# Earlier start for the first modulation columns and the first weight split, and finer pieces for the final scaling and the output stores

A Trainium2 kernel in raw Bass, reviewed for correctness before it was run.

## The reference

~~~python
import jax, jax.numpy as jnp
from jax import lax
import numpy as np
D_MODEL = 2048
BATCH = 1
SEQ = 256
DEPTH = 1
CHUNK = 64
EPS = 1e-6
POOL_WIDTH = 1024
POOL_WINDOWS = (2, 4, 8, 16)
N_POOL_GROUPS = 4
POOL_GROUP = POOL_WIDTH // N_POOL_GROUPS
N_Q_HEADS = 16
N_KV_HEADS = 4
HEAD_DIM = 64
ATTN_WIDTH = N_Q_HEADS * HEAD_DIM
KV_WIDTH = N_KV_HEADS * HEAD_DIM
WINDOW = 128
WINDOW_CHUNKS = WINDOW // CHUNK
CONV_WIDTH = 1024
CONV_KERNEL = 31
N_BRANCHES = 3
IN_SPLITS = (POOL_WIDTH, POOL_WIDTH, ATTN_WIDTH, KV_WIDTH, KV_WIDTH, ATTN_WIDTH,
             CONV_WIDTH, CONV_WIDTH, CONV_WIDTH, N_BRANCHES * D_MODEL)
IN_WIDTH = 2 * POOL_WIDTH + 2 * ATTN_WIDTH + 2 * KV_WIDTH + 3 * CONV_WIDTH + N_BRANCHES * D_MODEL
kernel_name = "hybrid_pool_swa_conformer_parallel"
def rms_norm(x, g):
    xf = x.astype(jnp.float32)
    y = xf * lax.rsqrt(jnp.mean(xf * xf, axis=-1, keepdims=True) + EPS)
    return y.astype(x.dtype) * g
def layer_norm(x, g, b):
    xf = x.astype(jnp.float32)
    mu = jnp.mean(xf, axis=-1, keepdims=True)
    var = jnp.mean(jnp.square(xf - mu), axis=-1, keepdims=True)
    return ((xf - mu) * lax.rsqrt(var + EPS)).astype(x.dtype) * g + b
def multiscale_pool(u, pool_w, pool_scale):
    B, S, _ = u.shape
    ug = u.astype(jnp.float32).reshape(B, S, N_POOL_GROUPS, POOL_GROUP)
    cs = jnp.cumsum(ug, axis=1)
    t = jnp.arange(S)
    means = []
    for gi, w in enumerate(POOL_WINDOWS):
        c_g = cs[:, :, gi]
        prev = jnp.pad(c_g, ((0, 0), (w, 0), (0, 0)))[:, :S]
        cnt = jnp.minimum(t + 1, w).astype(jnp.float32)[None, :, None]
        means.append((c_g - prev) / cnt)
    mixed = (jnp.stack(means, axis=2) - ug).astype(u.dtype)
    y = jnp.einsum('bsgc,gcd->bsgd', mixed, pool_w)
    return y.reshape(B, S, POOL_WIDTH) * pool_scale
def window_attention(q, k, v, sink):
    B, S = q.shape[:2]
    nc = S // CHUNK
    grp = N_Q_HEADS // N_KV_HEADS
    qc = q.reshape(B, nc, CHUNK, N_KV_HEADS, grp, HEAD_DIM)
    pad = WINDOW_CHUNKS * CHUNK
    def band(t):
        tp = jnp.pad(t, ((0, 0), (pad, 0), (0, 0), (0, 0)))
        tp = tp.reshape(B, nc + WINDOW_CHUNKS, CHUNK, N_KV_HEADS, HEAD_DIM)
        return jnp.concatenate([tp[:, i:i + nc] for i in range(WINDOW_CHUNKS + 1)], axis=2)
    kb, vb = band(k), band(v)
    s = jnp.einsum('bnqhgd,bnkhd->bnhgqk', qc, kb).astype(jnp.float32) * (HEAD_DIM ** -0.5)
    n_keys = (WINDOW_CHUNKS + 1) * CHUNK
    key_chunk = jnp.arange(nc)[:, None] - WINDOW_CHUNKS + jnp.arange(n_keys)[None, :] // CHUNK
    valid = (key_chunk >= 0)[None, :, None, None, None, :]
    s = jnp.where(valid, s, -jnp.inf)
    sk = sink.astype(jnp.float32).reshape(1, 1, N_KV_HEADS, grp, 1, 1)
    m = jnp.maximum(jnp.max(s, axis=-1, keepdims=True), sk)
    p = jnp.exp(s - m)
    denom = jnp.sum(p, axis=-1, keepdims=True) + jnp.exp(sk - m)
    p = (p / denom).astype(v.dtype)
    o = jnp.einsum('bnhgqk,bnkhd->bnqhgd', p, vb)
    return o.reshape(B, S, ATTN_WIDTH)
def conformer_conv(a, b, dw, dw_b, ln_g, ln_b, pw):
    g = a * jax.nn.sigmoid(b)
    gp = jnp.pad(g, ((0, 0), (CONV_KERNEL - 1, 0), (0, 0)))
    y = lax.conv_general_dilated(gp, dw[:, None, :], window_strides=(1,), padding='VALID',
                                 dimension_numbers=('NWC', 'WIO', 'NWC'),
                                 feature_group_count=CONV_WIDTH) + dw_b
    y = jax.nn.silu(layer_norm(y, ln_g, ln_b))
    return y @ pw
def setup_inputs(seed: int = 0) -> dict:
    key = jax.random.key(seed)
    ks = jax.random.split(key, 20)
    f32 = jnp.float32
    def nrm(k, shape, scale):
        return jax.random.normal(k, shape, f32) * scale
    L, D = DEPTH, D_MODEL
    return {
        "x": nrm(ks[0], (BATCH, SEQ, D), 1.0),
        "c": nrm(ks[1], (BATCH, D), 1.0),
        "norm_g": 1.0 + nrm(ks[2], (L, D), 0.05),
        "w_ada": nrm(ks[3], (L, D, 3 * D), 0.5 * D ** -0.5),
        "b_ada": nrm(ks[4], (L, 3 * D), 0.01),
        "w_in": nrm(ks[5], (L, D, IN_WIDTH), D ** -0.5),
        "pool_w": nrm(ks[6], (L, N_POOL_GROUPS, POOL_GROUP, POOL_GROUP), POOL_GROUP ** -0.5),
        "pool_scale": 1.0 + nrm(ks[7], (L, POOL_WIDTH), 0.1),
        "attn_sink": nrm(ks[8], (L, N_Q_HEADS), 1.0),
        "conv_dw": nrm(ks[9], (L, CONV_KERNEL, CONV_WIDTH), CONV_KERNEL ** -0.5),
        "conv_dw_b": nrm(ks[10], (L, CONV_WIDTH), 0.01),
        "conv_ln_g": 1.0 + nrm(ks[11], (L, CONV_WIDTH), 0.05),
        "conv_ln_b": nrm(ks[12], (L, CONV_WIDTH), 0.01),
        "conv_pw": nrm(ks[13], (L, CONV_WIDTH, CONV_WIDTH), CONV_WIDTH ** -0.5),
        "w_branch_pool": nrm(ks[14], (L, POOL_WIDTH, D), POOL_WIDTH ** -0.5),
        "w_branch_attn": nrm(ks[15], (L, ATTN_WIDTH, D), ATTN_WIDTH ** -0.5),
        "w_branch_conv": nrm(ks[16], (L, CONV_WIDTH, D), CONV_WIDTH ** -0.5),
        "w_out": nrm(ks[17], (L, D, D), D ** -0.5),
        "final_g": 1.0 + nrm(ks[18], (D,), 0.05),
    }
def reference(x, c, norm_g, w_ada, b_ada, w_in, pool_w, pool_scale, attn_sink, conv_dw, conv_dw_b,
              conv_ln_g, conv_ln_b, conv_pw, w_branch_pool, w_branch_attn, w_branch_conv, w_out,
              final_g):
    B, S, _ = x.shape
    split_idx = np.cumsum(IN_SPLITS)[:-1].tolist()
    c_act = jax.nn.silu(c)
    for l in range(DEPTH):
        mod = c_act @ w_ada[l] + b_ada[l]
        shift, scale, gate = jnp.split(mod, 3, axis=-1)
        h = rms_norm(x, norm_g[l]) * (1 + scale[:, None]) + shift[:, None]
        proj = h @ w_in[l]
        pool_u, pool_z, q, k, v, attn_z, conv_a, conv_b, conv_z, gates = jnp.split(proj, split_idx, axis=-1)
        y_pool = multiscale_pool(pool_u, pool_w[l], pool_scale[l]) * jax.nn.silu(pool_z)
        y_attn = window_attention(q.reshape(B, S, N_Q_HEADS, HEAD_DIM),
                                  k.reshape(B, S, N_KV_HEADS, HEAD_DIM),
                                  v.reshape(B, S, N_KV_HEADS, HEAD_DIM),
                                  attn_sink[l]) * jax.nn.silu(attn_z)
        y_conv = conformer_conv(conv_a, conv_b, conv_dw[l], conv_dw_b[l], conv_ln_g[l], conv_ln_b[l],
                                conv_pw[l]) * jax.nn.silu(conv_z)
        g_pool, g_attn, g_conv = jnp.split(jax.nn.sigmoid(gates), 3, axis=-1)
        merged = (g_pool * (y_pool @ w_branch_pool[l])
                  + g_attn * (y_attn @ w_branch_attn[l])
                  + g_conv * (y_conv @ w_branch_conv[l]))
        x = x + gate[:, None] * (merged @ w_out[l])
    return rms_norm(x, final_g)
_drawn_inputs = setup_inputs
def setup_inputs(seed=0):
    import zlib
    import numpy as np
    out = dict(_drawn_inputs(seed))
    spreads = {}
    factors = {'norm_g': 6.072,
     'b_ada': 8.0,
     'pool_scale': 5.814,
     'attn_sink': 8.0,
     'conv_dw_b': 64.0,
     'conv_ln_g': 49.522,
     'conv_ln_b': 200.0}
    for name, (base, spread) in spreads.items():
        noise = np.random.default_rng([zlib.crc32(name.encode()), seed]).standard_normal(out[name].shape)
        drawn = base * np.exp(spread * noise) if base else spread * noise
        out[name] = __import__('jax').numpy.asarray(drawn.astype(out[name].dtype))
    for name, factor in factors.items():
        out[name] = (out[name] * factor).astype(out[name].dtype)
    return out
~~~

## The kernel before

This version passed the check below.

Parts that the change does not touch are left out, as marked.

~~~python
import concourse.bass as bass
from concourse import mybir
from contextlib import ExitStack
P = 128
D_MODEL, SEQ = 2048, 256
TH = SEQ // P
KT = D_MODEL // P
COLS = 512
PK = 4
RING = 4
EPS = 1e-6
BRANCH = 1024
BT = BRANCH // P
TAPS = 31
HEADS, KV_HEADS, HEAD_DIM = 16, 4, 64
GROUP = HEADS // KV_HEADS
CHUNK = 64
WINDOWS = (2, 4, 8, 16)
PAD = 16
SLOT = TAPS - 1 + SEQ
COL_POOL_U, COL_POOL_Z, COL_Q, COL_KV, COL_ATTN_Z = 0, 1024, 2048, 3072, 3584
COL_CONV_A, COL_CONV_B, COL_CONV_Z, COL_GATES = 4608, 5632, 6656, 7680
MASKED = -1e30
V_NORM_G, V_B_ADA, V_POOL_SCALE, V_DW_B, V_LN_G, V_LN_B, V_ROWS = 0, 16, 64, 72, 80, 88, 96
CHUNKS = [("a0", 4), ("b0", 4), ("a1", 4), ("b1", 4), ("u0", 4), ("u1", 4), ("zp0", 4), ("zp1", 4),
# ... lines 26 to 30 left out
OPEN = ("a0", "b0", "a1", "b1", "u0", "u1", "zp0")
QUARTERS = 4
WIDTH = len(OPEN)
OPENING = WIDTH * QUARTERS
STAY = 2
NUM, CHUNK_OF, END = {}, {}, {}
# ... lines 37 to 46 left out
M_END = _m
LOADS = [(_kind, 0, _i) for _kind in ("scale", "shift") for _i in range(4)]
# ... lines 49 to 53 left out
GATE_AFTER = (112, 113, 115, 116, 118, 119, 121, 122, 124, 125, 127, 128, 130, 131, 133, 134)
# ... lines 55 to 58 left out
LOAD_OF = {load: g for g, load in enumerate(LOADS)}
RAWS = 6
SLOT_OF, BEFORE = [], []
_last = {_s: -1 for _s in range(RAWS)}
for _g in range(len(LOADS)):
# ... lines 64 to 66 left out
    _last[_s] = _g
def load_of(m):
    return LOAD_OF["weights", m, 0]
def landed(g):
    return 16 * sum(s == SLOT_OF[g] for s in SLOT_OF[:g + 1])
def shifts(g):
# ... lines 73 to 75 left out
TAPS_AT = {m: 4 for m in range(26, 88)}
QUAD = 32
def program(nc, a, out):
    F32 = mybir.dt.float32
    F32R = mybir.dt.float32r
    ALU = mybir.AluOpType
    ACT = mybir.ActivationFunctionType
    AX = mybir.AxisListType.X
    SHARE = 1280
    base = 16512
    KB = 1024
# ... lines 87 to 150 left out
    x_rstd = small[:, 50:52]
    mod_scale = small[:, 52:56]
    mod_shift = small[:, 56:60]
    row_max = small[:, 60:64]
# ... lines 155 to 158 left out
    out_sums = small[:, 80:88]
    out_rstd = small[:, 88:90]
    out_sum = small[:, 90:92]
    x_var = small[:, 92:94]
    newton = small[:, 94:96]
    ctx = ExitStack()
    with ctx:
        def bank(name, shape):
            return ctx.enter_context(nc.psum_tensor(name, shape, F32))
        def sem(name):
            return ctx.enter_context(nc.semaphore(name))
# ... lines 170 to 177 left out
        gate_b_loaded, x_res_loaded, final_loaded = sem("gate_b_loaded"), sem("x_res_loaded"), sem("final_loaded")
        stored = sem("stored")
        loaded = [sem(f"loaded_{s}") for s in range(RAWS)]
        high_done = sem("high_done")
        raw_done = sem("raw_done")
        shift_done = sem("shift_done")
        used = sem("used")
        acc_free = [sem("acc_even_free"), sem("acc_odd_free")]
        pool_chain, dve_chain = sem("pool_chain"), sem("dve_chain")
        ident_ready, consts_ready, pads_ready = sem("ident_ready"), sem("consts_ready"), sem("pads_ready")
        counts_ready = sem("counts_ready")
        vec_t, vec_ready, c_ready = sem("vec_transposed"), sem("vec_ready"), sem("c_ready")
        c_spread = sem("c_spread")
        first_loaded, first_high, first_low = sem("first_half_loaded"), sem("first_half_high"), sem("first_half_low")
        part_copied, part_added, part_done = sem("part_copied"), sem("part_added"), sem("part_done")
        part_silu = sem("part_silu")
        var_ready, root_ready = sem("var_ready"), sem("root_ready")
        x_squared, x_scaled = sem("x_squared"), sem("x_scaled")
        x_t, x_copied = sem("x_transposed"), sem("x_copied")
        shift_copied = sem("shift_copied")
        mod_t, mod_ready = sem("mod_transposed"), sem("mod_ready")
        h_full, h_high, h_ready = sem("h_full"), sem("h_high"), sem("h_ready")
        glu_ready, glu_t, glu_copied = sem("glu_ready"), sem("glu_transposed"), sem("glu_copied")
        conv_dve, ln_partial = sem("conv_dve"), sem("ln_partial")
        ln_summed, ln_centered, ln_squared = sem("ln_summed"), sem("ln_centered"), sem("ln_squared")
# ... lines 203 to 216 left out
        tile_summed, rstd_ready = sem("tile_summed"), sem("rstd_ready")
        out_ready, out_high = sem("out_ready"), sem("out_high_half_ready")
        block = ctx.enter_context(nc.Block())
        w_in = a["w_in"][0].rearrange("(k p) n -> p k n", p=P)
        w_ada = a["w_ada"][0].rearrange("(p k) n -> p k n", k=KT)
        w_pw = a["conv_pw"][0].rearrange("(k p) n -> p k n", p=P)
        w_out = a["w_out"][0].rearrange("(k p) n -> p k n", p=P)
        w_branch = [a[n][0].rearrange("(k p) n -> p k n", p=P)
                    for n in ("w_branch_pool", "w_branch_attn", "w_branch_conv")]
        x_rows = a["x"][0].rearrange("(h p) n -> p h n", p=P)
        out_rows = out[0].rearrange("(h p) n -> p h n", p=P)
        SOURCE = {"a0": (w_in, COL_CONV_A), "a1": (w_in, COL_CONV_A + COLS), "b0": (w_in, COL_CONV_B),
                  "b1": (w_in, COL_CONV_B + COLS), "kv": (w_in, COL_KV)}
# ... lines 230 to 245 left out
        PARTS = WIDTH - STAY
        part_banks = [pa[:, 0:COLS], pa[:, COLS:2 * COLS], pb[:, COLS:2 * COLS]]
        def part_turn(m, h):
            return 2 * (PARTS * (m // WIDTH) + m % WIDTH - STAY) + h
        def scale_columns(q):
            return pb[:, 1:1 + PK] if q else pb[:, COLS:COLS + PK]
        def x_side(b):
            return acc[b % 2][:, :, :].rearrange("p h (t s) -> p (h t) s", s=SEQ)
        UNITS = 2 * KV_HEADS
        PAIRS = GROUP // 2
# ... lines 256 to 264 left out
        def _(sp):
            sp.dma_start(c_in, a["c"][0].rearrange("(p k) -> p k", k=KT)).then_inc(c_loaded, 16)
            for g, (kind, q, i) in enumerate(LOADS):
                if g == 1:
                    for h in range(TH):
                        sp.dma_start(x_tok[:, h, :], x_rows[:, h, :]).then_inc(x_loaded[h], 16)
                before = BEFORE[g]
                if before >= 0 and LOADS[before][0] == "shift":
                    sp.wait_ge(shift_done, shifts(before))
                elif before >= 0:
                    sp.wait_ge(raw_done, raws(before))
                if kind == "weights":
                    name, piece, _ = CHUNK_OF[q]
                    w, col = SOURCE[name]
                    k0 = PK * piece
                else:
                    w, k0 = w_ada, PK * i
                    col = COLS * q + {"shift": 0, "scale": D_MODEL, "gate": 2 * D_MODEL}[kind]
                first = 0
                if g == load_of(0):
                    first = PK // 2
                    sp.dma_start(raw[SLOT_OF[g]][:, 0:first, :], w[:, k0:k0 + first, col:col + COLS]
                                 ).then_inc(first_loaded, 16)
                sp.dma_start(raw[SLOT_OF[g]][:, first:PK, :], w[:, k0 + first:k0 + PK, col:col + COLS]
                             ).then_inc(loaded[SLOT_OF[g]], 16)
            for h in range(TH):
                sp.wait_ge(out_ready, h + 1)
                sp.dma_start(out_rows[:, h, 0:SHARE], x_res[:, h, 0:SHARE]).then_inc(stored, 16)
            sp.wait_ge(stored, 16 * 2 * TH)
        @block.gpsimd
        def _(pool):
            count = [0]
            def chained(ins):
                count[0] += 1
                ins.then_inc(pool_chain, 1)
                pool.wait_ge(pool_chain, count[0])
            chained(nc.gpsimd.memset(ident[:, :], 0.0))
            nc.gpsimd.affine_select(out=ident[:, :], in_=ident[:, :], compare_op=ALU.not_equal, fill=1.0,
                                    base=0, pattern=[[-1, P]], channel_multiplier=1).then_inc(ident_ready, 1)
            for row, name, rows in ((V_NORM_G, "norm_g", 16), (V_B_ADA, "b_ada", 48),
                                    (V_POOL_SCALE, "pool_scale", 8), (V_DW_B, "conv_dw_b", 8),
                                    (V_LN_G, "conv_ln_g", 8), (V_LN_B, "conv_ln_b", 8)):
# ... lines 307 to 314 left out
            nc.gpsimd.memset(ones[:, :], 1.0)
            chained(nc.gpsimd.memset(mask[:, :], 0.0))
            nc.gpsimd.memset(mask[0:CHUNK, CHUNK:P], MASKED)
            nc.gpsimd.memset(mask[0:CHUNK, P + 3 * CHUNK:P + 4 * CHUNK], MASKED)
            nc.gpsimd.memset(mask[CHUNK:P, P:P + CHUNK], MASKED).then_inc(consts_ready, 1)
            pool.wait_ge(h_ready, KT)
            pool.dma_start(pool_w[:, :, :, :], a["pool_w"][0].rearrange("g (k p) n -> p g k n", p=P)
                           ).then_inc(pool_w_loaded, 16)
            nc.gpsimd.memset(conv_slots[:, 2:BT + 2, 0:TAPS - 1], 0.0)
            nc.gpsimd.memset(pool_in[:, :, 0:PAD], 0.0).then_inc(pads_ready, 1)
            pool.wait_ge(used, END["pw1"])
            pool.dma_start(x_res[:, :, :], x_rows).then_inc(x_res_loaded, 16)
            pool.dma_start(final_rows[:, :], a["final_g"].partition_broadcast(P)).then_inc(final_loaded, 16)
            pool.wait_ge(y_t, 6)
            pool.dma_start(gate_rows[:, :], a["b_ada"][0, 2 * D_MODEL:3 * D_MODEL].partition_broadcast(P)
                           ).then_inc(gate_b_loaded, 16)
        @block.scalar
        def _(act):
            def split(m):
                if m < M_END:
                    g = load_of(m)
                    act.wait_ge(loaded[SLOT_OF[g]], landed(g))
                    if m >= RING:
                        act.wait_ge(used, m - RING + 1)
                    nc.scalar.activation(wh[:, m % RING], raw[SLOT_OF[g]][:, :, :], ACT.Copy).then_inc(high_done, 1)
            def evacuate(name, dst, func):
                act.wait_ge(used, END[name])
                nc.scalar.activation(dst, sums_of(name)[:, :, :], func).then_inc(acc_free[NUM[name] % 2], 1)
            def spread(dst, src, ready, count, signal):
                act.wait_ge(ready, count)
                nc.scalar.activation(dst, src, ACT.Copy).then_inc(signal, 1)
            def by_tiles(bank_):
                return bank_[:, :].rearrange("p (t s) -> p t s", t=4)
            act.wait_ge(c_loaded, 16)
            nc.scalar.activation(c_act, c_in, ACT.Silu).then_inc(c_ready, 1)
            for h in range(TH):
                act.wait_ge(x_loaded[h], 16)
                if h:
                    act.wait_ge(x_squared, h)
                nc.scalar.activation(square_out[:, :], x_tok[:, h, :], ACT.Square,
                                     accum_out=x_sum[:, h:h + 1]).then_inc(x_squared, 1)
            act.wait_ge(var_ready, 1)
            nc.scalar.activation(x_rstd, x_var, ACT.Sqrt).then_inc(root_ready, 1)
            for b in range(4):
                spread(x_chan[:, 4 * b:4 * b + 4, :], x_side(b), x_t, b + 1, x_copied)
            def copy_shift(q):
                spread(shift_rows[:, :], pb[:, 0:COLS], shift_done, 4 * (q + 1), shift_copied)
            def first_split(half):
                g = load_of(0)
                tiles = slice(PK // 2 * half, PK // 2 * (half + 1))
                if half:
                    act.wait_ge(loaded[SLOT_OF[g]], landed(g))
                else:
                    act.wait_ge(first_loaded, 16)
                nc.scalar.activation(wh[:, 0, tiles, :], raw[SLOT_OF[g]][:, tiles, :], ACT.Copy
                                     ).then_inc(high_done if half else first_high, 1)
            def modulate_tile(t):
                act.wait_ge(mod_ready, 1)
                nc.scalar.activation(act_h[:, t, :], x_chan[:, t, :], ACT.Identity, scale=mod_scale[:, t:t + 1],
                                     bias=mod_shift[:, t:t + 1]).then_inc(h_high, 1)
            def modulate(q):
                act.wait_ge(mod_ready, q + 1)
                act.wait_ge(h_ready, PK * q)
                for t in range(PK):
                    last = nc.scalar.activation(h_tmp[:, t, :], x_chan[:, PK * q + t, :], ACT.Identity,
                                                scale=mod_scale[:, t:t + 1], bias=mod_shift[:, t:t + 1])
                last.then_inc(h_full, 1)
                act.wait_ge(h_full, q)
                nc.scalar.activation(act_h[:, PK * q:PK * q + PK, :], h_tmp[:, :, :], ACT.Copy).then_inc(h_high, PK)
            def keep(m):
                act.wait_ge(used, m + 1)
                for h in range(TH):
                    nc.scalar.activation(part[CHUNK_OF[m][0]][:, h, :], part_banks[part_turn(m, h) % 3], ACT.Copy
                                         ).then_inc(part_copied, 1)
            copy_shift(0)
            first_split(0)
            modulate_tile(0)
            modulate_tile(1)
            first_split(1)
            modulate_tile(2)
            modulate_tile(3)
            for k in range(QUARTERS - 1):
                m = WIDTH * k
                split(m + 1)
                split(m + 2)
                if k == 1:
                    keep(m - 1)
                split(m + 3)
                split(m + 4)
                if k == 0:
                    keep(m + 2)
# ... lines 406 to 415 left out
            def softmax_exp(u):
                width = P * (u % 2 + 1)
                act.wait_ge(max_ready, u + 1)
                for g in range(GROUP):
                    cols = slice(g * width, (g + 1) * width)
                    nc.scalar.activation(probs[:, cols], probs[:, cols], ACT.Exp, bias=neg_max[:, g:g + 1],
                                         accum_out=denom[:, g:g + 1])
                nc.scalar.activation(sink_exp, sink_exp, ACT.Exp).then_inc(exp_done, 1)
            def copy_probs(u):
                width = COLS * (u % 2 + 1)
                act.wait_ge(probs_td, u + 1)
                nc.scalar.activation(probs_t[:, :, :].rearrange("p k c -> p (k c)")[:, 0:width],
                                     pb[:, 0:width], ACT.Copy).then_inc(probs_copied, 1)
            def take_q(i):
                name = f"q{i}"
# ... lines 431 to 446 left out
            for m in range(OPENING - WIDTH - RING + 1, M_END):
# ... lines 448 to 518 left out
                if m == 99:
                    act.wait_ge(ln_scaled, 1)
                    for t in range(BT):
                        last = nc.scalar.activation(conv_slots[:, t, 0:SEQ], conv_slots[:, t, 0:SEQ], ACT.Silu,
                                                    scale=vec[:, V_LN_G + t:V_LN_G + t + 1],
                                                    bias=vec[:, V_LN_B + t:V_LN_B + t + 1])
                    last.then_inc(ln_silu, 1)
                if m == 100:
                    act.wait_ge(ln_silu, 1)
                    nc.scalar.activation(c_h[:, :, :], conv_acc, ACT.Copy).then_inc(ln_high, 1)
                if m in (111, 113):
                    b = (m - 111) // 2
# ... lines 531 to 533 left out
                    spread(act_h[:, 4 * j:4 * j + 4, :], by_tiles((pb, pb, pa, pb)[j]), y_t, 7 + j, y_high)
                if m in (140, 144, 148):
                    for h in range(TH):
                        square_result((m - 140) // 4, h, (m - 140) // 4 + 1)
                if m == 138:
                    nc.scalar.activation(out_rstd, x_var, ACT.Sqrt)
                split(m + RING)
            for h in range(TH):
                square_result(3, h, 4 + h)
                act.wait_ge(var_ready, 3 + h)
                nc.scalar.activation(out_rstd[:, h:h + 1], out_sum[:, h:h + 1], ACT.Sqrt).then_inc(root_ready, 1)
                act.wait_ge(rstd_ready, h + 1)
                half = x_res[:, h, SHARE:D_MODEL]
                nc.scalar.activation(half, half, ACT.Copy, scale=out_rstd[:, h:h + 1]).then_inc(out_high, 1)
                act.wait_ge(out_high, h + 1)
                act.dma_start(out_rows[:, h, SHARE:D_MODEL], half).then_inc(stored, 16)
        @block.vector
        def _(dve):
            count = [0]
            def chained(ins):
                count[0] += 1
                ins.then_inc(dve_chain, 1)
                dve.wait_ge(dve_chain, count[0])
            def split(m):
                if m < M_END:
                    dve.wait_ge(high_done, m + 1)
                    nc.vector.tensor_tensor(wl[:, m % RING], raw[SLOT_OF[load_of(m)]][:, :, :],
                                            wh[:, m % RING].bitcast(F32), ALU.subtract).then_inc(raw_done, 1)
            def low_halves(number, dst_h, dst_l, src):
                dve.wait_ge(y_high, number)
                nc.vector.tensor_tensor(dst_l, src[:, :].rearrange("p (t s) -> p t s", t=4),
                                        dst_h.bitcast(F32), ALU.subtract).then_inc(y_ready, 1)
            def inverse_root(root, var, tmp, number):
                dve.wait_ge(root_ready, number)
                chained(nc.vector.reciprocal(root, root))
                chained(nc.vector.scalar_tensor_tensor(tmp, root, -0.5, root, ALU.mult, ALU.mult))
                chained(nc.vector.tensor_tensor(tmp, tmp, var, ALU.mult))
                chained(nc.vector.scalar_tensor_tensor(root, tmp, 1.5, root, ALU.add, ALU.mult))
            def vectors():
                dve.wait_ge(vec_t, 1)
                nc.vector.tensor_copy(vec[:, :], pa[:, 0:V_ROWS])
                nc.vector.tensor_copy(taps[:, :].rearrange("p (i r) -> p i r", i=2),
                                      pa[:, 128:640].rearrange("p (i r) -> p i r", i=2)[:, :, 0:124]
                                      ).then_inc(vec_ready, 1)
                dve.wait_ge(vec_ready, 1)
                scale_b = vec[:, V_B_ADA + KT:V_B_ADA + 2 * KT]
                chained(nc.vector.tensor_scalar(scale_b, scale_b, 1.0, None, ALU.add))
            def scale_piece(q, i):
                g = LOAD_OF["scale", q, i]
                if q and i == 0:
                    dve.wait_ge(mod_t, q)
                dve.wait_ge(loaded[SLOT_OF[g]], landed(g))
                if i:
                    dve.wait_ge(raw_done, raws(LOAD_OF["scale", q, i - 1]))
                for t in range(PK):
                    src, column = raw[SLOT_OF[g]][:, t, :], c_act[:, PK * i + t:PK * i + t + 1]
                    if i == 0 and t == 0:
                        last = nc.vector.tensor_scalar(ada_sums[:, :], src, column, None, ALU.mult)
                    else:
                        last = nc.vector.scalar_tensor_tensor(ada_sums[:, :], src, column, ada_sums[:, :],
                                                              ALU.mult, ALU.add)
                    if t < PK - 1:
                        chained(last)
                last.then_inc(raw_done, 1)
            def first_split_rest():
                tiles = slice(PK // 2, PK)
                dve.wait_ge(high_done, 1)
                nc.vector.tensor_tensor(wl[:, 0, tiles, :], raw[SLOT_OF[load_of(0)]][:, tiles, :],
                                        wh[:, 0, tiles, :].bitcast(F32), ALU.subtract).then_inc(raw_done, 1)
            def first_split_tile(t):
                dve.wait_ge(first_high, 1)
                nc.vector.tensor_tensor(wl[:, 0, t, :], raw[SLOT_OF[load_of(0)]][:, t, :], wh[:, 0, t, :].bitcast(F32),
                                        ALU.subtract).then_inc(first_low, 1)
            def modulation_columns(q):
                k = PK * q
                dve.wait_ge(mod_t, q + 1)
                if q:
                    dve.wait_ge(h_high, PK * q)
                chained(nc.vector.tensor_tensor(mod_scale, scale_columns(q), vec[:, V_B_ADA + KT + k:V_B_ADA + KT + k + 4],
                                                ALU.add))
                nc.vector.tensor_tensor(mod_scale, mod_scale, vec[:, V_NORM_G + k:V_NORM_G + k + 4], ALU.mult)
                groups = pb[:, 0:COLS].rearrange("p (t g r) -> p t g r", t=PK, g=PK)[:, :, :, 0]
                chained(nc.vector.tensor_reduce(mod_shift, groups, AX, ALU.add))
                nc.vector.tensor_tensor(mod_shift, mod_shift, vec[:, V_B_ADA + k:V_B_ADA + k + 4], ALU.add
                                        ).then_inc(mod_ready, 1)
            def hidden_tile(t):
                dve.wait_ge(mod_ready, 1)
                chained(nc.vector.tensor_scalar(h_tmp[:, t, :], x_chan[:, t, :], mod_scale[:, t:t + 1],
                                                mod_shift[:, t:t + 1], ALU.mult, ALU.add))
                dve.wait_ge(h_high, t + 1)
                nc.vector.tensor_tensor(act_l[:, t, :], h_tmp[:, t, :], act_h[:, t, :].bitcast(F32), ALU.subtract
                                        ).then_inc(h_ready, 1)
            def hidden_low(q):
                dve.wait_ge(h_high, PK * (q + 1))
                nc.vector.tensor_tensor(act_l[:, PK * q:PK * q + PK, :], h_tmp[:, :, :],
                                        act_h[:, PK * q:PK * q + PK, :].bitcast(F32), ALU.subtract).then_inc(h_ready, PK)
            def add_part(m):
                total = part[CHUNK_OF[m][0]]
                dve.wait_ge(used, m + 1)
                dve.wait_ge(part_copied, 2 * PARTS)
                for h in range(TH):
                    nc.vector.tensor_tensor(total[:, h, :], part_banks[part_turn(m, h) % 3], total[:, h, :], ALU.add
                                            ).then_inc(part_added, 1)
            def last_part(name):
                total = part[name][:, :, :]
                dve.wait_ge(used, END[name])
                dve.wait_ge(part_added, 4 * PARTS)
                ins = nc.vector.tensor_tensor(total, sums_of(name)[:, :, :], total, ALU.add)
                if name in NUM:
                    ins.then_inc(acc_free[NUM[name] % 2], 1)
                    dve.wait_ge(*freed(name))
                    nc.vector.engine_nop().then_inc(part_done, 1)
                else:
                    ins.then_inc(part_done, 1)
            dve.wait_ge(c_ready, 1)
            nc.vector.tensor_copy(c_wide[:, :, :], c_act.unsqueeze(2).broadcast_to([P, KT, QUAD])).then_inc(c_spread, 1)
            scale_piece(0, 0)
            dve.wait_ge(x_squared, 2)
            nc.vector.tensor_scalar(x_var, x_sum, 1.0 / D_MODEL, EPS, ALU.mult, ALU.add).then_inc(var_ready, 1)
            dve.wait_ge(var_ready, 1)
            inverse_root(x_rstd, x_var, newton, 1)
            for h in range(TH):
                last = nc.vector.tensor_scalar(x_tok[:, h, :], x_tok[:, h, :], x_rstd[:, h:h + 1], None, ALU.mult)
            last.then_inc(x_scaled, 1)
            scale_piece(0, 1)
            scale_piece(0, 2)
            scale_piece(0, 3)
            vectors()
            modulation_columns(0)
            hidden_tile(0)
            first_split_tile(0)
            hidden_tile(1)
            first_split_tile(1)
            first_split_rest()
            hidden_tile(2)
            hidden_tile(3)
            dve.wait_ge(counts_ready, 1)
            for g in range(4):
                chained(nc.vector.tensor_scalar(inv_count[:, g, :], inv_count[:, 3, :], float(WINDOWS[g]), None, ALU.min))
            chained(nc.vector.reciprocal(inv_count[:, :, :], inv_count[:, :, :]))
            for k in range(QUARTERS - 1):
                m = WIDTH * k
                split(m + 1)
                split(m + 2)
                if k == 2:
# ... lines 679 to 747 left out
            def score_max(u):
# ... lines 749 to 762 left out
                nc.vector.scalar_tensor_tensor(masked, scores, HEAD_DIM ** -0.5,
                                               shown.unsqueeze(1).broadcast_to([P, GROUP, width]),
                                               ALU.mult, ALU.add).then_inc(scores_read, 1)
                dve.wait_ge(scores_read, u + 1)
                chained(nc.vector.tensor_reduce(row_max, masked, AX, ALU.max))
                chained(nc.vector.tensor_tensor(highest, highest, sink, ALU.max))
                nc.vector.tensor_tensor(sink_exp.rearrange("p (j g) -> p j g", j=2), sink, highest, ALU.subtract)
                nc.vector.tensor_scalar(neg_max, row_max, -1.0, None, ALU.mult).then_inc(max_ready, 1)
            def denominators(u):
                dve.wait_ge(exp_done, u + 1)
# ... lines 773 to 784 left out
            def merge(branch, j):
# ... lines 786 to 795 left out
                else:
                    nc.vector.tensor_tensor(gates, sums_of(name)[:, :, :], gates, ALU.mult
                                            ).then_inc(acc_free[NUM[name] % 2], 1)
                    dve.wait_ge(*freed(name))
                    nc.vector.tensor_tensor(total, total, gates, ALU.add).then_inc(merged_ready, 1)
            def gate_piece(q, i):
                g = LOAD_OF["gate", q, i]
                dve.wait_ge(loaded[SLOT_OF[g]], landed(g))
                if q and i == 0:
                    dve.wait_ge(gate_rows_mm, q)
                for t in range(PK):
# ... lines 807 to 809 left out
                    else:
# ... lines 811 to 814 left out
                        last = nc.vector.scalar_tensor_tensor(gate_sums[:, :], src, column, gate_sums[:, :],
                                                              ALU.mult, ALU.add)
                    last.then_inc(gate_summed if t < PK - 1 else raw_done, 1)
            def residual(j):
                name, cols = f"o{j}", bass.ts(j, COLS)
# ... lines 820 to 836 left out
            for m in range(OPENING - WIDTH - RING + 1, M_END):
# ... lines 838 to 882 left out
                if m == 98:
                    dve.wait_ge(ln_sq_summed, 1)
                    nc.vector.tensor_scalar(ln_stat[:, :], pa[:, COLS:COLS + SEQ], 1.0 / BRANCH, EPS,
                                            ALU.mult, ALU.add).then_inc(var_ready, 1)
                    dve.wait_ge(var_ready, 2)
                    inverse_root(ln_rstd[:, :], ln_stat[:, :], ln_newton[:, :], 2)
# ... lines 889 to 905 left out
                if m in (116, 122, 128, 134):
# ... lines 907 to 909 left out
                    row = gate_rows[:, bass.ts(q, COLS)]
                    nc.vector.tensor_tensor(row, row, pa[:, 0:COLS], ALU.add).then_inc(gate_added, 1)
                if m in (131, 133, 135, 137):
                    j = (m - 131) // 2
                    tiles = slice(4 * j, 4 * j + 4)
                    low_halves(7 + j, act_h[:, tiles, :], act_l[:, tiles, :], (pb, pb, pa, pb)[j])
                if m in (140, 144, 148):
                    if m == 140:
# ... lines 918 to 936 left out
            assert taps_done == BT * TAPS
            cols = slice(3 * COLS, D_MODEL)
            for h in range(TH):
                rest = x_res[:, h, cols]
                dve.wait_ge(tile_summed, h + 1)
                chained(nc.vector.tensor_tensor(out_tmp[:, h, :], sums_of("o3")[:, h, :], gate_rows[:, cols],
                                                ALU.mult))
                nc.vector.tensor_tensor(rest, rest, out_tmp[:, h, :], ALU.add).then_inc(res_ready, 1)
                dve.wait_ge(res_squared, 3 * TH + h + 1)
                total = out_sum[:, h:h + 1]
                chained(nc.vector.tensor_reduce(total, out_sums[:, 4 * h:4 * h + 4], AX, ALU.add))
                nc.vector.tensor_scalar(total, total, 1.0 / D_MODEL, EPS, ALU.mult, ALU.add).then_inc(var_ready, 1)
                chained(nc.vector.tensor_tensor(rest, rest, final_rows[:, cols], ALU.mult))
                dve.wait_ge(var_ready, 3 + h)
                inverse_root(out_rstd[:, h:h + 1], total, newton[:, h:h + 1], 3 + h)
                nc.vector.engine_nop().then_inc(rstd_ready, 1)
                half = x_res[:, h, 0:SHARE]
                nc.vector.tensor_scalar(half, half, out_rstd[:, h:h + 1], None, ALU.mult).then_inc(out_ready, 1)
        @block.tensor
        def _(pe):
            def products(lhs_h, lhs_l, k, slot, i, sums, h, begin, end):
                tokens = slice(P * h, P * (h + 1))
                xh, xl = lhs_h[:, k, tokens], lhs_l[:, k, tokens]
                nc.tensor.matmul(sums, xh, wh[:, slot, i, :], start=begin, stop=False)
                nc.tensor.matmul(sums, xh, wl[:, slot, i, :], start=False, stop=False)
                return nc.tensor.matmul(sums, xl, wh[:, slot, i, :], start=False, stop=end)
            def piece(lhs_h, lhs_l, k0, m, sums, first, last):
                pe.wait_ge(raw_done, raws(load_of(m)))
                for i in range(PK):
                    for h in range(TH):
# ... lines 967 to 969 left out
            def first_piece(sums):
                for i in range(PK):
# ... lines 972 to 974 left out
                    if i == PK // 2:
                        pe.wait_ge(raw_done, raws(load_of(0)))
                    for h in range(TH):
                        ins = products(act_h, act_l, i, 0, i, sums[:, h, :], h, i == 0, False)
# ... lines 979 to 987 left out
            def shift_piece(q, i):
                g = LOAD_OF["shift", q, i]
                pe.wait_ge(loaded[SLOT_OF[g]], landed(g))
                if q and i == 0:
                    pe.wait_ge(mod_ready, q)
                for t in range(PK):
                    rows = slice(QUAD * t, QUAD * (t + 1))
                    ins = nc.tensor.matmul(pb[rows, 0:COLS], c_wide[:, PK * i + t, :], raw[SLOT_OF[g]][:, t, :],
                                           start=(i == 0), stop=(i == 3), tile_position=(0, QUAD * t))
                ins.then_inc(shift_done, 1)
            def scale_sums(q):
                pe.wait_ge(raw_done, raws(LOAD_OF["scale", q, 3]))
                pe.wait_ge(consts_ready, 1)
                for t in range(PK):
# ... lines 1002 to 1004 left out
            def modulation(q):
# ... lines 1006 to 1008 left out
                if q:
                    ins = scale_sums(q)
                ins.then_inc(mod_t, 1)
            def halves(m):
                pe.wait_ge(raw_done, raws(load_of(m)))
                for h in range(TH):
                    turn = part_turn(m, h)
# ... lines 1016 to 1033 left out
            pe.wait_ge(x_scaled, 1)
            pe.wait_ge(c_spread, 1)
            x_transposes(0)
            x_transposes(1)
            shift_piece(0, 0)
            x_transposes(2)
            shift_piece(0, 1)
            x_transposes(3)
            pe.wait_ge(vec_loaded, 16 * 6)
            pe.wait_ge(tap_loaded, 16 * 2)
            nc.tensor.transpose(pa[:, 0:V_ROWS], vec_rows[0:V_ROWS, :], ident[0:V_ROWS, 0:V_ROWS])
            nc.tensor.transpose(pa[:, 128:252], tap_rows[0:124, 0, :], ident[0:124, 0:124])
            nc.tensor.transpose(pa[:, 384:508], tap_rows[0:124, 1, :], ident[0:124, 0:124]).then_inc(vec_t, 1)
            shift_piece(0, 2)
            scale_sums(0)
            shift_piece(0, 3)
            modulation(0)
            pe.wait_ge(x_copied, 4)
            pe.wait_ge(vec_ready, 1)
            for k in range(QUARTERS - 1):
                if k:
                    pe.wait_ge(h_ready, PK * (k + 1))
                for j in range(WIDTH):
                    m = WIDTH * k + j
                    if m == 0:
                        first_piece(sums_of(OPEN[0]))
                    elif j < STAY:
                        piece(act_h, act_l, PK * k, m, sums_of(OPEN[j]), k == 0, False)
                    else:
                        halves(m)
                    if 1 <= j < 5:
                        shift_piece(k + 1, j - 1)
                    if j == 5:
                        modulation(k + 1)
            pe.wait_ge(h_ready, KT)
            def pool_mix(i):
                pe.wait_ge(mixed_ready, i + 1)
# ... lines 1071 to 1073 left out
                for h in range(TH):
                    for gg in range(2):
                        g = 2 * i + gg
                        for k in range(2):
                            lo = PAD + P * h
                            ins = nc.tensor.matmul(dst[:, COLS * h + SEQ * gg:COLS * h + SEQ * (gg + 1)],
                                                   pool_in[:, 2 * g + k, lo:lo + P], pool_w[:, g, k, :],
                                                   start=(k == 0), stop=(k == 1))
                ins.then_inc(pool_mm, 1)
# ... lines 1083 to 1225 left out
            for h in range(TH):
                for r in range(RING):
                    m = M_END - RING + r
                    if h == 0:
                        pe.wait_ge(raw_done, raws(load_of(m)))
                    for i in range(PK):
                        ins = products(act_h, act_l, PK * r + i, m % RING, i, sums_of("o3")[:, h, :], h,
                                       r == 0 and i == 0, r == RING - 1 and i == PK - 1)
                ins.then_inc(tile_summed, 1)
_INPUTS = ["x", "c", "norm_g", "w_ada", "b_ada", "w_in", "pool_w", "pool_scale", "attn_sink", "conv_dw",
           "conv_dw_b", "conv_ln_g", "conv_ln_b", "conv_pw", "w_branch_pool", "w_branch_attn",
           "w_branch_conv", "w_out", "final_g"]
def kernel(**inputs):
# ... lines 1239 to 1243 left out
    for name in _INPUTS:
        array = np.ascontiguousarray(inputs[name])
        arrays[f"in_{name}"] = array
        args[name] = nc.dram_tensor(f"in_{name}", array.shape, mybir.dt.from_np(array.dtype),
                                    kind="ExternalInput").ap()
    out = nc.dram_tensor("out", (1, SEQ, D_MODEL), mybir.dt.float32, kind="ExternalOutput").ap()
# ... lines 1250 to 1253 left out
~~~

## The change

The change shortens the kernel's two exposed ends. At the start, the scale half of the first modulation is computed as soon as its column sums are in PSUM, under a new semaphore. The first weight tiles are rounded and split one tile at a time, so the low part of tile 0 is ready before the modulation finishes. At the end, each half of the sequence is scaled and stored in four column pieces instead of two, so that the output DMAs begin sooner.

~~~diff
--- before.py
+++ after.py
@@ -186,9 +186,9 @@
         pool_chain, dve_chain = sem("pool_chain"), sem("dve_chain")
         ident_ready, consts_ready, pads_ready = sem("ident_ready"), sem("consts_ready"), sem("pads_ready")
         counts_ready = sem("counts_ready")
         vec_t, vec_ready, c_ready = sem("vec_transposed"), sem("vec_ready"), sem("c_ready")
-        c_spread = sem("c_spread")
+        c_spread, first_scale_t = sem("c_spread"), sem("first_scale_transposed")
         first_loaded, first_high, first_low = sem("first_half_loaded"), sem("first_half_high"), sem("first_half_low")
         part_copied, part_added, part_done = sem("part_copied"), sem("part_added"), sem("part_done")
         part_silu = sem("part_silu")
         var_ready, root_ready = sem("var_ready"), sem("root_ready")
@@ -287,11 +287,13 @@
                                  ).then_inc(first_loaded, 16)
                 sp.dma_start(raw[SLOT_OF[g]][:, first:PK, :], w[:, k0 + first:k0 + PK, col:col + COLS]
                              ).then_inc(loaded[SLOT_OF[g]], 16)
             for h in range(TH):
-                sp.wait_ge(out_ready, h + 1)
-                sp.dma_start(out_rows[:, h, 0:SHARE], x_res[:, h, 0:SHARE]).then_inc(stored, 16)
-            sp.wait_ge(stored, 16 * 2 * TH)
+                for n in range(2):
+                    cols = slice(SHARE // 2 * n, SHARE // 2 * (n + 1))
+                    sp.wait_ge(out_ready, 2 * h + n + 1)
+                    sp.dma_start(out_rows[:, h, cols], x_res[:, h, cols]).then_inc(stored, 16)
+            sp.wait_ge(stored, 16 * 4 * TH)
         @block.gpsimd
         def _(pool):
             count = [0]
             def chained(ins):
@@ -358,17 +360,16 @@
             for b in range(4):
                 spread(x_chan[:, 4 * b:4 * b + 4, :], x_side(b), x_t, b + 1, x_copied)
             def copy_shift(q):
                 spread(shift_rows[:, :], pb[:, 0:COLS], shift_done, 4 * (q + 1), shift_copied)
-            def first_split(half):
+            def first_split_tile(t):
+                act.wait_ge(first_loaded, 16)
+                nc.scalar.activation(wh[:, 0, t, :], raw[SLOT_OF[load_of(0)]][:, t, :], ACT.Copy).then_inc(first_high, 1)
+            def first_split_rest():
                 g = load_of(0)
-                tiles = slice(PK // 2 * half, PK // 2 * (half + 1))
-                if half:
-                    act.wait_ge(loaded[SLOT_OF[g]], landed(g))
-                else:
-                    act.wait_ge(first_loaded, 16)
-                nc.scalar.activation(wh[:, 0, tiles, :], raw[SLOT_OF[g]][:, tiles, :], ACT.Copy
-                                     ).then_inc(high_done if half else first_high, 1)
+                tiles = slice(PK // 2, PK)
+                act.wait_ge(loaded[SLOT_OF[g]], landed(g))
+                nc.scalar.activation(wh[:, 0, tiles, :], raw[SLOT_OF[g]][:, tiles, :], ACT.Copy).then_inc(high_done, 1)
             def modulate_tile(t):
                 act.wait_ge(mod_ready, 1)
                 nc.scalar.activation(act_h[:, t, :], x_chan[:, t, :], ACT.Identity, scale=mod_scale[:, t:t + 1],
                                      bias=mod_shift[:, t:t + 1]).then_inc(h_high, 1)
@@ -386,12 +387,13 @@
                 for h in range(TH):
                     nc.scalar.activation(part[CHUNK_OF[m][0]][:, h, :], part_banks[part_turn(m, h) % 3], ACT.Copy
                                          ).then_inc(part_copied, 1)
             copy_shift(0)
-            first_split(0)
+            first_split_tile(0)
+            first_split_tile(1)
             modulate_tile(0)
             modulate_tile(1)
-            first_split(1)
+            first_split_rest()
             modulate_tile(2)
             modulate_tile(3)
             for k in range(QUARTERS - 1):
                 m = WIDTH * k
@@ -542,12 +544,13 @@
                 square_result(3, h, 4 + h)
                 act.wait_ge(var_ready, 3 + h)
                 nc.scalar.activation(out_rstd[:, h:h + 1], out_sum[:, h:h + 1], ACT.Sqrt).then_inc(root_ready, 1)
                 act.wait_ge(rstd_ready, h + 1)
-                half = x_res[:, h, SHARE:D_MODEL]
-                nc.scalar.activation(half, half, ACT.Copy, scale=out_rstd[:, h:h + 1]).then_inc(out_high, 1)
-                act.wait_ge(out_high, h + 1)
-                act.dma_start(out_rows[:, h, SHARE:D_MODEL], half).then_inc(stored, 16)
+                for n, (lo, hi) in enumerate(((SHARE, SHARE + 448), (SHARE + 448, D_MODEL))):
+                    some = x_res[:, h, lo:hi]
+                    nc.scalar.activation(some, some, ACT.Copy, scale=out_rstd[:, h:h + 1]).then_inc(out_high, 1)
+                    act.wait_ge(out_high, 2 * h + n + 1)
+                    act.dma_start(out_rows[:, h, lo:hi], some).then_inc(stored, 16)
         @block.vector
         def _(dve):
             count = [0]
             def chained(ins):
@@ -600,23 +603,26 @@
                 dve.wait_ge(high_done, 1)
                 nc.vector.tensor_tensor(wl[:, 0, tiles, :], raw[SLOT_OF[load_of(0)]][:, tiles, :],
                                         wh[:, 0, tiles, :].bitcast(F32), ALU.subtract).then_inc(raw_done, 1)
             def first_split_tile(t):
-                dve.wait_ge(first_high, 1)
+                dve.wait_ge(first_high, t + 1)
                 nc.vector.tensor_tensor(wl[:, 0, t, :], raw[SLOT_OF[load_of(0)]][:, t, :], wh[:, 0, t, :].bitcast(F32),
                                         ALU.subtract).then_inc(first_low, 1)
             def modulation_columns(q):
                 k = PK * q
                 dve.wait_ge(mod_t, q + 1)
                 if q:
                     dve.wait_ge(h_high, PK * q)
-                chained(nc.vector.tensor_tensor(mod_scale, scale_columns(q), vec[:, V_B_ADA + KT + k:V_B_ADA + KT + k + 4],
-                                                ALU.add))
-                nc.vector.tensor_tensor(mod_scale, mod_scale, vec[:, V_NORM_G + k:V_NORM_G + k + 4], ALU.mult)
+                    scale_part(q)
                 groups = pb[:, 0:COLS].rearrange("p (t g r) -> p t g r", t=PK, g=PK)[:, :, :, 0]
                 chained(nc.vector.tensor_reduce(mod_shift, groups, AX, ALU.add))
                 nc.vector.tensor_tensor(mod_shift, mod_shift, vec[:, V_B_ADA + k:V_B_ADA + k + 4], ALU.add
                                         ).then_inc(mod_ready, 1)
+            def scale_part(q):
+                k = PK * q
+                chained(nc.vector.tensor_tensor(mod_scale, scale_columns(q), vec[:, V_B_ADA + KT + k:V_B_ADA + KT + k + 4],
+                                                ALU.add))
+                nc.vector.tensor_tensor(mod_scale, mod_scale, vec[:, V_NORM_G + k:V_NORM_G + k + 4], ALU.mult)
             def hidden_tile(t):
                 dve.wait_ge(mod_ready, 1)
                 chained(nc.vector.tensor_scalar(h_tmp[:, t, :], x_chan[:, t, :], mod_scale[:, t:t + 1],
                                                 mod_shift[:, t:t + 1], ALU.mult, ALU.add))
@@ -658,13 +664,15 @@
             scale_piece(0, 1)
             scale_piece(0, 2)
             scale_piece(0, 3)
             vectors()
+            dve.wait_ge(first_scale_t, 1)
+            scale_part(0)
+            first_split_tile(0)
             modulation_columns(0)
             hidden_tile(0)
-            first_split_tile(0)
+            first_split_tile(1)
             hidden_tile(1)
-            first_split_tile(1)
             first_split_rest()
             hidden_tile(2)
             hidden_tile(3)
             dve.wait_ge(counts_ready, 1)
@@ -949,10 +957,11 @@
                 chained(nc.vector.tensor_tensor(rest, rest, final_rows[:, cols], ALU.mult))
                 dve.wait_ge(var_ready, 3 + h)
                 inverse_root(out_rstd[:, h:h + 1], total, newton[:, h:h + 1], 3 + h)
                 nc.vector.engine_nop().then_inc(rstd_ready, 1)
-                half = x_res[:, h, 0:SHARE]
-                nc.vector.tensor_scalar(half, half, out_rstd[:, h:h + 1], None, ALU.mult).then_inc(out_ready, 1)
+                for lo in (0, SHARE // 2):
+                    some = x_res[:, h, lo:lo + SHARE // 2]
+                    nc.vector.tensor_scalar(some, some, out_rstd[:, h:h + 1], None, ALU.mult).then_inc(out_ready, 1)
         @block.tensor
         def _(pe):
             def products(lhs_h, lhs_l, k, slot, i, sums, h, begin, end):
                 tokens = slice(P * h, P * (h + 1))
@@ -1044,9 +1053,9 @@
             nc.tensor.transpose(pa[:, 0:V_ROWS], vec_rows[0:V_ROWS, :], ident[0:V_ROWS, 0:V_ROWS])
             nc.tensor.transpose(pa[:, 128:252], tap_rows[0:124, 0, :], ident[0:124, 0:124])
             nc.tensor.transpose(pa[:, 384:508], tap_rows[0:124, 1, :], ident[0:124, 0:124]).then_inc(vec_t, 1)
             shift_piece(0, 2)
-            scale_sums(0)
+            scale_sums(0).then_inc(first_scale_t, 1)
             shift_piece(0, 3)
             modulation(0)
             pe.wait_ge(x_copied, 4)
             pe.wait_ge(vec_ready, 1)
~~~

## The check

The check is the build for the chip, then a run in the instruction-level simulator with its race detector on. The run must end, and the outputs must be finite and agree with the reference within bounds. The ways it can end:

A. it passes
B. a data race: two accesses to the same memory (SBUF, PSUM or DRAM) that nothing orders, a PSUM bank conflict among them
C. a semaphore race: a wait that different increments can meet, or an increment or clear that is not ordered with a wait and can change what the wait sees
D. deadlock or hang: instructions wait on each other for ever, whether the build finds the cycle, the simulator stops, or the run times out
E. NaN or inf turns up in an output or on the way
F. wrong values: finite, but they differ from the reference by more than the check allows
G. a read of memory that was never written or still holds another tile's data, or an access out of bounds
H. the build refuses the kernel: no space, an operand or instruction that the hardware rules do not allow, or a check of the builder such as low-precision accumulation
I. the chip stops the program with an error

## The review, before the run

**New early read of the scale columns.** `scale_sums(0).then_inc(first_scale_t, 1)` is the only increment and `dve.wait_ge(first_scale_t, 1)` the only wait.
- `scale_sums` must return its last instruction. `ins = scale_sums(q)` already relies on that for q > 0.
- For q = 0 the data is `pb[:, COLS:COLS + PK]`, the second bank of `pb`.
- While DVE reads it, PE runs `shift_piece(0, 3)` and the modulation transposes, and ACT runs `copy_shift(0)`. All of these use `pb[:, 0:COLS]`, the first bank, so no bank is shared.
- The next writer of the second bank is `part_banks[2]`, first used at m = 3, turn 2. PE has by then waited for hidden tiles that DVE produces after `scale_part(0)`.

**`mod_scale`.** The first write is chained. The second is followed in DVE order by the `mod_shift` add that increments `mod_ready`, and both ACT and DVE readers wait on `mod_ready`. For q > 0, `scale_part(q)` sits under `if q:` after both `mod_t` and `h_high`, as the arithmetic did before. For q = 0 it runs once, by the explicit call. Its `vec` inputs are finished by `vectors()`.

**Deadlock at the start.** DVE now waits for `first_high` 1 before it waits for `mod_t` 1.
- ACT gives `first_high` after `copy_shift(0)`, which needs `shift_done` 4, and after `first_loaded`.
- The loads up to that point depend only on the scale and shift pieces of q = 0. None of those needs `mod_ready`.
- `scale_sums(0)` needs the scale `raw_done` counts, which DVE gives before `vectors()`, and `consts_ready` from Pool. `vec_t` comes earlier in PE order.
- There is no cycle.

**First split.** ACT increments `first_high` once per tile, twice in all, and DVE waits for `t + 1`, so each low half reads a finished high half.
- `high_done` still rises once for the rest, and `first_split_rest` still gives the `raw_done` count.
- Both tile reads of the raw slot precede that `raw_done` on DVE, so SP cannot refill the slot early.

**Reordered `first_low` and `h_ready`.** This is the place that deserves the least trust. `first_low` t + 1 now precedes hidden tile t, where it used to follow it. PE must therefore wait for `h_ready` separately in `first_piece`, and three lines there are not shown. Tiles 2 and 3 need an `h_ready` wait in any case. An unconditional `h_ready` wait plus a conditional `first_low` wait fills exactly three lines.

**Earlier write of `wl` slot 0.** SBUF is laid out by hand, so an overlay matters. When `first_high` reaches 1, `shift_done` 4 has passed, so the vector, tap and x transposes are complete. Only the modulation transposes may still be reading, and they read `shift_rows` and `ident`. `shift_rows` is written again in later quarters while the `wl` ring is live, so sharing that memory would already have broken the previous version.

**Final stores.**
- DVE pieces are 0:640 and 640:1280. `out_ready` reaches 4, and SP waits for 1, 2, 3, 4.
- ACT pieces are 1280:1728 and 1728:2048, which cover the rest with no gap or overlap. `out_high` reaches 4, against waits `2 * h + n + 1`.
- SP issues 4 DMAs and ACT issues 4. At 16 each that is 128, equal to `16 * 4 * TH`. `stored` is waited on only at its full total, so arrival order does not matter.
- In-place scaling of one piece touches different columns from the piece being stored.
- The DVE outer variable `cols` is not overwritten, because the new loop uses `lo` and `some`.
- `out_rstd` for h = 1 is a different column from the one still used for h = 0.

**Numerics and build.** Each element gets the same operations as before, and shapes stay 128 partitions with contiguous fp32 rows. One more semaphore is allocated. The full list is partly hidden, but the visible names are below the 256 on the core, of which some are reserved.

Chances: A 92%, B 3%, C 1%, D 1%, E 0.5%, F 1%, G 0.5%, H 0.8%, I 0.2%.

Forecast: A

## The result

The version passed the check. It also gave the right result on a Trainium2 chip.

## An earlier try

An earlier version of this change failed with a data race:

~~~text
PsumBankConflict: PSUM bank conflict (core 0): Activation READ(side_b) and the earlier DVE READ(side_b) both use PSUM bank 6, partitions 0-31, and nothing orders them: the earlier instruction is DVE instruction #30 and engine Activation is only synchronized with DVE instructions through #24. Two engines may not access one 2048-byte PSUM bank within the same 32-partition quadrant at the same time, reads included and whether or not their bytes overlap (here partitions 0-127 on DVE and 0-127 on Activation): the bank is one single-ported RAM per partition and the hardware does not arbitrate. On trn2 the NEFF runs to completion and NRT reports TRAINIUM_NC_ERROR_TYPE_PSUM_COLLISION (NRT_EXEC_COMPLETED_WITH_ERR, code 1004), a colliding read can return corrupted data and a colliding Activation or DVE write is mostly dropped; measured for every pairing of a PE write, an Activation read or write and a DVE read or write in one block, clean across quadrants and across banks. Order the two with a semaphore wait, or put them on different banks. (neuron-cc's scheduler fences such pairs, in a pass concourse does not run; Tile serializes the accesses to each PSUM bank.)
[cut]
~~~

From that version to this one:

~~~diff
--- before.py
+++ after.py
@@ -181,19 +181,19 @@
         high_done = sem("high_done")
         raw_done = sem("raw_done")
         shift_done = sem("shift_done")
         used = sem("used")
         acc_free = [sem("acc_even_free"), sem("acc_odd_free")]
         pool_chain, dve_chain = sem("pool_chain"), sem("dve_chain")
         ident_ready, consts_ready, pads_ready = sem("ident_ready"), sem("consts_ready"), sem("pads_ready")
         counts_ready = sem("counts_ready")
         vec_t, vec_ready, c_ready = sem("vec_transposed"), sem("vec_ready"), sem("c_ready")
-        c_spread, first_scale_t, first_shift_copied = sem("c_spread"), sem("first_scale_transposed"), sem("first_shift_copied")
+        c_spread, first_scale_t = sem("c_spread"), sem("first_scale_transposed")
         first_loaded, first_high, first_low = sem("first_half_loaded"), sem("first_half_high"), sem("first_half_low")
         part_copied, part_added, part_done = sem("part_copied"), sem("part_added"), sem("part_done")
         part_silu = sem("part_silu")
         var_ready, root_ready = sem("var_ready"), sem("root_ready")
         x_squared, x_scaled = sem("x_squared"), sem("x_scaled")
         x_t, x_copied = sem("x_transposed"), sem("x_copied")
         shift_copied = sem("shift_copied")
         mod_t, mod_ready = sem("mod_transposed"), sem("mod_ready")
         h_full, h_high, h_ready = sem("h_full"), sem("h_high"), sem("h_ready")
@@ -381,20 +381,19 @@
                                                 scale=mod_scale[:, t:t + 1], bias=mod_shift[:, t:t + 1])
                 last.then_inc(h_full, 1)
                 act.wait_ge(h_full, q)
                 nc.scalar.activation(act_h[:, PK * q:PK * q + PK, :], h_tmp[:, :, :], ACT.Copy).then_inc(h_high, PK)
             def keep(m):
                 act.wait_ge(used, m + 1)
                 for h in range(TH):
                     nc.scalar.activation(part[CHUNK_OF[m][0]][:, h, :], part_banks[part_turn(m, h) % 3], ACT.Copy
                                          ).then_inc(part_copied, 1)
-            act.wait_ge(shift_done, 4)
-            nc.scalar.activation(shift_rows[:, 0:SEQ], pb[:, 0:SEQ], ACT.Copy).then_inc(shift_copied, 1)
+            copy_shift(0)
             first_split_tile(0)
             first_split_tile(1)
             modulate_tile(0)
             modulate_tile(1)
             first_split_rest()
             modulate_tile(2)
             modulate_tile(3)
             for k in range(QUARTERS - 1):
                 m = WIDTH * k
@@ -662,20 +661,18 @@
             for h in range(TH):
                 last = nc.vector.tensor_scalar(x_tok[:, h, :], x_tok[:, h, :], x_rstd[:, h:h + 1], None, ALU.mult)
             last.then_inc(x_scaled, 1)
             scale_piece(0, 1)
             scale_piece(0, 2)
             scale_piece(0, 3)
             vectors()
             dve.wait_ge(first_scale_t, 1)
             scale_part(0)
-            dve.wait_ge(shift_done, 4)
-            nc.vector.tensor_copy(shift_rows[:, SEQ:COLS], pb[:, SEQ:COLS]).then_inc(first_shift_copied, 1)
             first_split_tile(0)
             modulation_columns(0)
             hidden_tile(0)
             first_split_tile(1)
             hidden_tile(1)
             first_split_rest()
             hidden_tile(2)
             hidden_tile(3)
             dve.wait_ge(counts_ready, 1)
@@ -1053,19 +1050,18 @@
             x_transposes(3)
             pe.wait_ge(vec_loaded, 16 * 6)
             pe.wait_ge(tap_loaded, 16 * 2)
             nc.tensor.transpose(pa[:, 0:V_ROWS], vec_rows[0:V_ROWS, :], ident[0:V_ROWS, 0:V_ROWS])
             nc.tensor.transpose(pa[:, 128:252], tap_rows[0:124, 0, :], ident[0:124, 0:124])
             nc.tensor.transpose(pa[:, 384:508], tap_rows[0:124, 1, :], ident[0:124, 0:124]).then_inc(vec_t, 1)
             shift_piece(0, 2)
             scale_sums(0).then_inc(first_scale_t, 1)
             shift_piece(0, 3)
-            pe.wait_ge(first_shift_copied, 1)
             modulation(0)
             pe.wait_ge(x_copied, 4)
             pe.wait_ge(vec_ready, 1)
             for k in range(QUARTERS - 1):
                 if k:
                     pe.wait_ge(h_ready, PK * (k + 1))
                 for j in range(WIDTH):
                     m = WIDTH * k + j
                     if m == 0:
~~~

## Why

The run decides the outcome: the build passed, the simulator with its race detector ended clean, and the values agreed. The code shows why the riskiest places hold.

**Early read of the scale columns.** `scale_sums(0).then_inc(first_scale_t, 1)` is paired with `dve.wait_ge(first_scale_t, 1)`, one increment against one wait.
- For q = 0 the columns are `pb[:, COLS:COLS + PK]`, in the second bank of `pb`.
- PE may still be in `shift_piece(0, 3)`, which writes `pb[rows, 0:COLS]`. ACT's `copy_shift(0)` reads `pb[:, 0:COLS]`. Both stay in the first bank.
- PE next writes the second bank at m = 3: `part_turn(3, 0)` is 2, which selects `pb[:, COLS:2 * COLS]`. Before that, m = 0 waits at `pe.wait_ge(raw_done, raws(load_of(0)))`, and DVE gives that count in `first_split_rest()`, after `scale_part(0)`.

The slip that would break this is to use the q > 0 placement, `pb[:, 1:1 + PK]`, for q = 0. The early DVE read would then share a bank with PE and ACT work that nothing orders against it (not run).

**The first bank of `pb`.** The earlier try decides here. It split the shift copy: ACT read `pb[:, 0:SEQ]` and DVE read `pb[:, SEQ:COLS]`, each after `shift_done` 4 and neither ordered against the other. The columns were disjoint but the bank was one, and the detector named an ACT read and a DVE read of `side_b` in bank 6.

In the passing version ACT alone makes that copy with `copy_shift(0)`. DVE reads the bank later, in the `mod_shift` reduction, after `dve.wait_ge(mod_t, q + 1)`. `mod_t` comes from PE's modulation transposes, which consume `shift_rows`. The transposes themselves and PE's own wait on `shift_copied` are in lines left out; the clean run is the evidence for that order.

**Start-up cycle.** `mod_ready` 1 now lies behind `first_split_tile(0)`, hence behind `first_high` and `first_loaded`. The old order had no such dependency.
- PE's `shift_piece(1, 0)` waits for `mod_ready` 1. If SP's first weight load had to wait for that piece to free a raw slot, the kernel would deadlock.
- The slot tables are partly left out, but PE's order excludes this. `shift_piece(1, 0)` is issued after the pieces for m = 0 and m = 1, and m = 0 waits for the `raw_done` that needs that load. Such a wait in SP would already have hung the version before, which passed.

**The first split.** ACT increments `first_high` once per tile and DVE waits for `t + 1`. Keeping the old wait of 1 would have covered tile 0 alone. Tile 1's subtraction would then have been ordered only by the wait for `h_high` 1 in `hidden_tile(0)`, which ACT gives after `first_split_tile(1)` (not run). `first_low` 1 no longer follows hidden tile 0 on DVE, so PE needs a separate `h_ready` order. Those lines in `first_piece` are left out, and the clean run is the evidence for them.

**Final stores.**
- `out_ready` reaches 4 and SP waits for 1, 2, 3, 4.
- `out_high` reaches 4 and ACT waits for `2 * h + n + 1`.
- The pieces 0:640, 640:1280, 1280:1728 and 1728:2048 tile the row.
- Eight DMAs give 128 on `stored`, equal to `16 * 4 * TH`, and the only wait on it is for that full total.

Keeping `h + 1` on SP would have let the second store of h = 0 start on the first piece's increment (not run).

The evidence does not settle whether the change saves time.

## On a chip

This version was also run on a Trainium2 chip and gave the right result, so little is left open about correctness; that rests on the result shown. In general the orderings matter there because, by the Trainium skill's page "PSUM — Partial Sum Buffer", the chip does not arbitrate two engines in one bank and quadrant, reads against reads included, and a collision can return wrong data. Nothing shown gives the run time on the chip.

## The review in hindsight

The forecast was right. The deciding step was the bank split: "All of these use `pb[:, 0:COLS]`, the first bank, so no bank is shared", together with finding the next writer of the second bank at m = 3.

Two steps could have been argued further. The review did not spell out why the DVE reduction of the first bank comes after ACT's `copy_shift(0)`, an order that the change leaves as it was. That is the engine pair and the bank on which the earlier try collided. The chain, partly in lines left out, is `copy_shift(0)`, then PE's transposes, then `mod_t`, then DVE.

The deadlock paragraph states that the loads "depend only on the scale and shift pieces of q = 0". That was right, and it could have been closed without the slot tables, which are partly left out. In the version before, PE issued `shift_piece(1, 0)` after the m = 0 products, and the next `raw_done` on DVE after `scale_piece(0, 3)` was that of the first split. Any later dependency of the first weight load would have hung that version, which passed. The review did mark its inference about `first_piece` as the place deserving the least trust, which was fair.

## What to carry to other kernels

When work is moved to another engine or started earlier, list for each PSUM bank every engine that can be in it at that moment. Disjoint columns do not help, and two reads collide as well, as the earlier try showed. When one store or split becomes several, recount every increment against every wait, including the final total. When a wait moves ahead of a signal that other engines need, follow the new dependency back through the loads to make sure it does not close a cycle.
